# A change to a kernel

A Trainium2 kernel in raw Bass. Each change is traced through the code before it is run; then its result is given, and at the end why.

## The inputs

From the reference program:

~~~python
D_MODEL = 1024
BATCH = 1
SEQ = 256
DEPTH = 2
GRID_W = 64
CTX_LEN = 256
HEAD_DIM = 64
ROPE_PAIRS_PER_AXIS = HEAD_DIM // 4
ROPE_THETA = 10000.0
EPS = 1e-6
Q_BLOCK = 128
NA_HEADS = 8
WIN_ROWS = 8
WIN_COLS = 16
GQA_HEADS = 8
GQA_KV_HEADS = 2
NA_W = NA_HEADS * HEAD_DIM
GQA_Q_W = GQA_HEADS * HEAD_DIM
GQA_KV_W = GQA_KV_HEADS * HEAD_DIM
AB_SPLITS = [NA_W, 2 * NA_W, 3 * NA_W, 3 * NA_W + GQA_Q_W, 3 * NA_W + GQA_Q_W + GQA_KV_W]
AB_IN = 3 * NA_W + GQA_Q_W + 2 * GQA_KV_W
AB_OUT = NA_W + GQA_Q_W
DIFF_HEADS = D_MODEL // (2 * HEAD_DIM)
DIFF_W = DIFF_HEADS * 2 * HEAD_DIM
DIFF_IN = 3 * DIFF_W
N_EXPERTS = 64
TOP_K = 8
D_EXPERT = D_MODEL // 4
ROUTED_SCALE = 2.5
MOE_BLOCK = 128
N_EVEN = (DEPTH + 1) // 2
N_ODD = DEPTH // 2
kernel_name = 'hybrid_na_gqa_diffattn_moe_dit'
_drawn_inputs = setup_inputs
def setup_inputs(seed: int = 0) -> dict:
    key = jax.random.key(seed)
    keys = jax.random.split(key, 29)
    D, E, F = D_MODEL, N_EXPERTS, D_EXPERT
    def normal(i, shape, scale):
        return jax.random.normal(keys[i], shape, jnp.float32) * scale
    def gain(i, shape):
        return 1.0 + normal(i, shape, 0.05)
    return {
        'x': normal(0, (BATCH, SEQ, D), 1.0),
        'c': normal(1, (BATCH, D), 1.0),
        'ctx': normal(2, (BATCH, CTX_LEN, D), 1.0),
        'c_ctx': normal(3, (D,), 1.0),
        'ada_w': normal(4, (DEPTH, D, 6 * D), 0.5 * D ** -0.5),
        'ada_b': normal(5, (DEPTH, 6 * D), 0.02),
        'norm_mix': gain(6, (DEPTH, D)),
        'norm_ffn': gain(7, (DEPTH, D)),
        'ab_w_in': normal(8, (N_EVEN, D, AB_IN), D ** -0.5),
        'ab_w_out': normal(9, (N_EVEN, AB_OUT, D), AB_OUT ** -0.5),
        'na_rpb': normal(10, (N_EVEN, NA_HEADS, 2 * WIN_ROWS - 1, 2 * WIN_COLS - 1), 0.05),
        'gqa_q_gain': gain(11, (N_EVEN, HEAD_DIM)),
        'gqa_k_gain': gain(12, (N_EVEN, HEAD_DIM)),
        'diff_w_in': normal(13, (N_ODD, D, DIFF_IN), D ** -0.5),
        'diff_w_out': normal(14, (N_ODD, DIFF_W, D), DIFF_W ** -0.5),
        'diff_lq1': normal(15, (N_ODD, HEAD_DIM), 0.1),
        'diff_lk1': normal(16, (N_ODD, HEAD_DIM), 0.1),
        'diff_lq2': normal(17, (N_ODD, HEAD_DIM), 0.1),
        'diff_lk2': normal(18, (N_ODD, HEAD_DIM), 0.1),
        'diff_sub_gain': gain(19, (N_ODD, 2 * HEAD_DIM)),
        'router_w': normal(20, (DEPTH, D, E), D ** -0.5),
        'router_bias': normal(21, (DEPTH, E), 0.01),
        'expert_w_gate': normal(22, (DEPTH, E, D, F), D ** -0.5),
        'expert_w_up': normal(23, (DEPTH, E, D, F), D ** -0.5),
        'expert_w_down': normal(24, (DEPTH, E, F, D), F ** -0.5),
        'shared_w_gate': normal(25, (DEPTH, D, F), D ** -0.5),
        'shared_w_up': normal(26, (DEPTH, D, F), D ** -0.5),
        'shared_w_down': normal(27, (DEPTH, F, D), F ** -0.5),
        'final_norm': gain(28, (D,)),
    }
def setup_inputs(seed=0):
    import zlib
    import numpy as np
    out = dict(_drawn_inputs(seed))
    spreads = {}
    factors = {'na_rpb': 8.0,
     'gqa_q_gain': 5.254,
     'gqa_k_gain': 6.732,
     'diff_lk1': 2.781,
     'diff_lk2': 3.674,
     'diff_sub_gain': 3.006}
    for name, (base, spread) in spreads.items():
        noise = np.random.default_rng([zlib.crc32(name.encode()), seed]).standard_normal(out[name].shape)
        drawn = base * np.exp(spread * noise) if base else spread * noise
        out[name] = jnp.asarray(drawn.astype(out[name].dtype))
    for name, factor in factors.items():
        out[name] = (out[name] * factor).astype(out[name].dtype)
    return out
~~~

## The kernel

This version passes the check below. Parts that the changes do not touch are left out, as marked.

~~~python
from contextlib import ExitStack
import numpy as np
import concourse.bass as bass
from concourse import mybir
F32 = mybir.dt.float32
BF16 = mybir.dt.bfloat16
I32 = mybir.dt.int32
ALU = mybir.AluOpType
ACT = mybir.ActivationFunctionType
AX = mybir.AxisListType.X
P = 128
D = 1024
KD = D // P
CTX = 256
# ... lines 15 to 23 left out
DIFF_HEADS = 8
EPS = 1e-6
SCALE = HEAD ** -0.5
E = 64
# ... lines 28 to 34 left out
SLOTS = 128
BIG = 16384
# ... lines 37 to 51 left out
RING = 4
WEIGHT_RINGS = ((4, 5), (6, 5))
UNIT = 32
UNITS = SLOTS // UNIT
BATCH = 4
# ... lines 57 to 62 left out
        self.R = (len(units) + UNITS - 1) // UNITS
        self.U = self.R * UNITS
        self.units = units + [(-1, 0)] * (self.U - len(units))
        self.batches = (self.R + BATCH - 1) // BATCH
# ... lines 67 to 73 left out
        self.at = {rank: q for q, rank in enumerate(self.seq)}
# ... lines 75 to 100 left out
        places, at = {}, 0
# ... lines 102 to 145 left out
    for half in range(2):
# ... lines 147 to 175 left out
    for i, plan in enumerate(PLANS):
# ... lines 177 to 180 left out
        self.core, self.nc, self.name, self.sems = core, core.nc, name, []
# ... lines 182 to 188 left out
    def sem(self, name):
        s = self.sem_stack.enter_context(self.nc.semaphore(f"{self.name}_{name}"))
        self.sems.append(s)
        return s
    def pool_sem(self, name):
        return self.nc.alloc_semaphore(f"{self.name}_{name}")
# ... lines 195 to 206 left out
        self.eng, self.sem, self.n = eng, sem, 0
# ... lines 208 to 211 left out
BLOCK = 512
STREAM = 4
AB_FIRST = 3
HEAD_LO, HEAD_HI = 7, 10
# ... lines 216 to 266 left out
        self.ps = ctx.enter_context(nc.psum_tensor("ps", [P, 8, 512], F32))
# ... lines 268 to 270 left out
    def c(self, name):
        return self.const[:, CONST[name][0]:CONST[name][1]]
# ... lines 273 to 283 left out
        self.core, self.jobs, self.first = core, jobs, first
        self.sum_banks, self.col_banks = sum_banks, col_banks
        self.part = st.sb("part", [P, 2, BLOCK])
# ... lines 287 to 291 left out
        core, nc = self.core, self.core.nc
# ... lines 293 to 295 left out
        bank = self.sum_banks[n % len(self.sum_banks)]
# ... lines 297 to 302 left out
        core, nc = self.core, self.core.nc
# ... lines 304 to 306 left out
        bank = self.col_banks[n % len(self.col_banks)]
# ... lines 308 to 315 left out
    def dve_finish_layer(self, link, layer, mine=None):
        core, nc = self.core, self.core.nc
        per = BLOCK // P
        mine = mine or [b for l, b in self.jobs if l == layer]
        lo, hi = per * min(mine), per * (max(mine) + 1)
# ... lines 321 to 337 left out
        bank = self.sum_banks[n % len(self.sum_banks)]
# ... lines 339 to 348 left out
        self.core, self.jobs, self.first, self.bank = core, jobs, first, bank
        part = st.sb("part", [P, 2, BLOCK])
        self.part = [part[:, 0, :], part[:, 1, :]] + [rows[:, i * BLOCK:(i + 1) * BLOCK] for i in range(2, PARTS)]
# ... lines 352 to 358 left out
        self.sums, self.turns = 0, 0
        self.rows = {l: rows[:, i * BLOCK:(i + 1) * BLOCK] for i, l in enumerate(self.layers)}
    def pe_sums(self, pe, n):
        core, nc = self.core, self.core.nc
# ... lines 363 to 367 left out
        self.sums = n + 1
# ... lines 369 to 380 left out
        at = 8 * self.of[layer].index(n)
# ... lines 382 to 385 left out
    def pe_turn(self, pe, layer):
        core, nc = self.core, self.core.nc
        last, blocks = self.of[layer][-1], len(self.of[layer])
        self.turns += 1
        pe.wait_ge(self.part_ready, self.sums)
        for i in range(PARTS):
            pe.wait_ge(self.rows_in[i], 32 * ((last + PARTS - i) // PARTS))
        for j in range(4):
            mm = nc.tensor.matmul(core.ps[:, self.bank, 2 * blocks * j:2 * blocks * (j + 1)],
                                  self.rows[layer][0:8 * blocks, j * P:(j + 1) * P],
                                  core.c("fours")[0:8 * blocks, 0:2 * blocks], start=True, stop=True)
        mm.then_inc(self.layer_turned, 1)
    def dve_layer(self, dve, layer, link):
        at, blocks = self.layers.index(layer), len(self.of[layer])
        dve.wait_ge(self.layer_turned, at + 1)
        mine = [self.jobs[n][1] for n in self.of[layer]]
        turned = self.core.ps[:, self.bank, 0:8 * blocks].rearrange("p (j n s) -> p j n s", j=4, s=STREAMS)
        runs = [(i, next((m for m in range(i, blocks) if m + 1 == blocks or mine[m + 1] != mine[m] + 1)) + 1)
                for i in range(blocks) if i == 0 or mine[i] != mine[i - 1] + 1]
        for lo, hi in runs:
# ... lines 406 to 410 left out
        for lo, hi in runs:
# ... lines 412 to 414 left out
        core, nc = self.core, self.core.nc
# ... lines 416 to 437 left out
        self.core, self.tiles = core, tiles
# ... lines 439 to 458 left out
MOD_BLOCKS = 6 * D // BLOCK
MOD_FIRST = 2 * D // BLOCK
# ... lines 461 to 468 left out
        turned, taken = st.sem("turned"), [st.sem("taken_dve"), st.sem("taken_act")]
        mod_ready = st.sem("mod_ready")
        part = st.sb("part", [P, BLOCK])
# ... lines 472 to 560 left out
                nc.tensor.transpose(core.ps[:, 5, 0:P], rows[:], core.c("ident")).then_inc(rowsT, 1)
# ... lines 562 to 638 left out
        self.core, self.a, self.w = core, a, w
# ... lines 640 to 647 left out
        self.qk_ready, self.turned = st.sem("qk_ready"), st.sem("turned")
        self.taken = [st.sem("taken_dve"), st.sem("taken_act")]
# ... lines 650 to 669 left out
        core, nc = self.core, self.core.nc
        gain, sq, ss, sk, tmp, kdup = self.gain, self.sq, self.ss, self.sk, self.tmp, self.kdup
        q, k = self.w.qb, self.w.kvb[:, :, 0:GQA_KV * HEAD]
        link = Chain(dve, self.own)
# ... lines 674 to 704 left out
    def pe_turn(self, pe):
        nc = self.core.nc
        pe.wait_ge(self.qk_ready, 1)
        for n, (kind, c) in enumerate(self.ITEMS):
            for t in range(TILES):
                src = self.w.qb[:, t, c * P:(c + 1) * P] if kind == "q" else \
                    self.kdup[:, t, c].rearrange("p u d -> p (u d)")
                mm = nc.tensor.transpose(self.core.ps[:, n, t * P:(t + 1) * P], src, self.core.c("ident"))
            mm.then_inc(self.turned, 1)
# ... lines 714 to 721 left out
        summed, taken = st.sem("summed"), st.sem("taken")
# ... lines 723 to 798 left out
        turned, pT_ready, summed, out_done = st.sem("turned"), st.sem("pT_ready"), st.sem("summed"), st.sem("out_done")
# ... lines 800 to 802 left out
        rest = LateModulation(core, st, [(0, b) for b in range(MOD_FIRST, MOD_BLOCKS)] + [(1, b) for b in range(MOD_BLOCKS) if not HEAD_LO <= b < HEAD_HI],
                              core.stream.start["ada_rest"], 7, core.pool[:, 3, :])
# ... lines 805 to 970 left out
def project_out(core, layer, which_w, tiles, oT_at, r, sw, heads=None):
    nc = core.nc
    streams = sorted({t // 2 for t in tiles})
    NT, NS = len(tiles), len(streams)
    LAST = NT - 1
    ffn_gate = r.ffn_gate
    with Stage(core, f"out{layer}") as st:
# ... lines 978 to 985 left out
        turned, h_dve, h_act = st.sem("turned"), st.sem("h_dve"), st.sem("h_act")
# ... lines 987 to 1005 left out
        with nc.Block() as block:
# ... lines 1007 to 1017 left out
            def _(pe):
# ... lines 1019 to 1050 left out
                def raw_turn(half):
# ... lines 1052 to 1055 left out
                    for k in range(4):
                        at = (4 * half + k) * P
                        mm = nc.tensor.transpose(core.ps[:, 6 + half, k * P:(k + 1) * P],
                                                 core.x[:, tiles[LAST], at:at + P], core.c("ident"))
# ... lines 1060 to 1222 left out
        NT = len(tiles)
        self.out = out
        self.layer, self.plan, self.tiles = layer, PLANS[layer], tiles
# ... lines 1226 to 1236 left out
    def wait_scattered(self, eng):
        eng.wait_ge(self.scattered[0], 16 * ((self.plan.R + 1) // 2))
        eng.wait_ge(self.scattered[1], 16 * (self.plan.R // 2))
# ... lines 1240 to 1248 left out
def feed_forward(core, r, sw, final_norm):
    nc = core.nc
    plan, layer, tiles = r.plan, r.layer, r.tiles
    U, R, W = plan.U, plan.R, plan.W
    GU, DR = plan.gu_ring, plan.d_ring
    NT, t0 = len(tiles), tiles[0]
# ... lines 1255 to 1257 left out
    last = r.out is not None
    XS = RING - 1 if last else RING
    with Stage(core, f"ffn{layer}") as st:
# ... lines 1261 to 1278 left out
        place, place_u = st.sb("place", [P, NT, E]), st.sb("place_u", [P, NT, U])
# ... lines 1280 to 1282 left out
        onehot = st.sb("onehot", [P, NT, BATCH * UNITS, UNIT], BF16)
        chosen = st.sb("chosen", [P, BATCH, 16])
        part = st.sb("part", [P, 3, BATCH])
        gate = st.sb("gate", [P, plan.batches * BATCH])
# ... lines 1287 to 1292 stand in the diff
        shared_wgu = sw.wgu[:].rearrange("p k g f -> p (k g f)")
        if GU == STREAM:
            y = shared_wgu[:, 0:2 * D].rearrange("p (i d) -> p i d", i=2)
# ... lines 1296 to 1301 stand in the diff
            back_hot = sw.rw[:].rearrange("p k e -> p (k e)").rearrange("p (i c) -> p i c", i=2)
# ... lines 1303 to 1316 left out
        r.slots = wgu
# ... lines 1318 to 1321 left out
        counted, vg_ready, vg_turned, vgT_ready = (st.sem(n) for n in ("counted", "vg_ready", "vg_turned", "vgT_ready"))
# ... lines 1323 to 1338 stand in the diff
        hid_turned, hidT_ready = st.sem("hid_turned"), st.sem("hidT_ready")
        down0_ready, down1_ready = st.sem("down0_ready"), st.sem("down1_ready")
        y0_ready, y1_ready = st.sem("y0_ready"), st.sem("y1_ready")
        fb_free, fb_placed, fb_place, fb_w_in, fb_hot_ready, fb_summed, fb_index = (
            st.sem(n) for n in ("fb_free", "fb_placed", "fb_place", "fb_w_in", "fb_hot_ready", "fb_summed", "fb_index"))
        fb_x_turned, fb_xT_ready, fb_gu_ready, fb_silu_ready, fb_hid_ready = (
# ... lines 1345 to 1351 stand in the diff
        back_bank = lambda n: (1, 6)[n % 2]
        sh_bank = lambda i: 4 if i % 2 == 0 else 6 if last else 2
        gu_bank = lambda n: 0 if last else n % 2
        down_bank = lambda half: 1 if last else 2 + half
        x_bank = lambda half: 2 if last else 4 + half
        hid_bank, (info_bank, info_at) = (3, (3, F)) if last else (6, (7, 0))
        fb_x_bank, fb_place_bank, fb_hid_bank, (fb_info_bank, fb_info_at) = (2, 1, 1, (1, F)) if last else (4, 4, 6, (7, 0))
# ... lines 1359 to 1379 left out
        def pe_shared_gate_up(pe, i, lo=0, hi=KD):
            if i >= 2:
                pe.wait_ge(sh_hid, i - 1)
            for k in range(lo, hi):
                mm = nc.tensor.matmul(core.ps[:, i % 2, :], h(k, i), sw.wgu[:, k].rearrange("p g f -> p (g f)"),
                                      start=k == 0, stop=k == KD - 1)
            if hi == KD:
                mm.then_inc(sh_gu, 1)
# ... lines 1388 to 1392 left out
        def dve_shared_hidden(dve, i):
# ... lines 1394 to 1396 left out
            nc.vector.tensor_tensor(hid[:, i % 2, :], sg[:, i % 2, :], core.ps[:, i % 2, F:2 * F],
                                    ALU.mult).then_inc(sh_hid, 1)
        def pe_shared_turn(pe, i):
            pe.wait_ge(sh_hid, i + 1)
            if i == 0:
                pe.wait_ge(taken, 2 * NT)
            else:
                pe.wait_ge(sh_hidT, i)
            for k in range(KF):
                mm = nc.tensor.transpose(core.ps[:, 6, k * P:(k + 1) * P], hid[:, i % 2, k * P:(k + 1) * P],
                                         core.c("ident"))
# ... lines 1408 to 1413 left out
        def pe_shared_down(pe, i):
            pe.wait_ge(sh_hidT, i + 1)
            if i == 0:
                pe.wait_ge(wd_in, 16)
                pe.wait_ge(g_taken, NT // 2)
            elif i == 1:
                pe.wait_ge(scratch_free, 1)
                pe.wait_ge(sums_used, 1)
            else:
# ... lines 1423 to 1441 left out
        def wd_at(s, half, k):
            at = k * D + half * 512
# ... lines 1444 to 1447 left out
        def sp_gate_up_halves(sp, q):
            sp.wait_ge(gu_ready, plan.last(q - GU) + 1)
            e = r.expert(sp, q)
            for lo, sem in ((0, half_in[SPLIT.index(q)]), (HALF_K, gu_in[q % GU])):
                for i, src in enumerate((r.gate_src, r.up_src)):
                    sp.dma_start(wgu[q % GU][:, i, lo:lo + HALF_K], r.of(src, e)[:, lo:lo + HALF_K]).then_inc(sem, 16)
        def sp_gate_up(sp, q):
# ... lines 1455 to 1457 left out
            if q >= GU:
                sp.wait_ge(gu_ready, plan.last(q - GU) + 1)
# ... lines 1460 to 1462 left out
        def sp_down(sp, q):
            if q >= DR:
                sp.wait_ge(down1_ready, plan.last(q - DR) + 1)
            elif q < 2:
                sp.wait_ge(scratch_free, 1)
# ... lines 1468 to 1472 left out
        def pool_gather(pool, n, last_row):
            s = n % XS
            if n >= XS:
                pool.wait_ge(xb_turned, n - XS + 1)
            pool.wait_ge(index_ready, n // BATCH + 1)
            pool.sem_inc(gathers, 1)
            pool.indirect_dma_start(out=xs[:, s, :], out_offset=None, in_=r.h_rows,
                                    in_offset=bass.IndirectOffsetOnAxis(ap=index[:, n, 0:1], axis=0),
                                    bounds_check=last_row, oob_is_err=False).then_inc(gathered[s], 16)
        def pool_scatter(pool, n, last_out):
            pool.wait_ge(y0_ready, n + 1)
            pool.wait_ge(y1_ready, n + 1)
            pool.sem_inc(scatters, 1)
            pool.indirect_dma_start(out=r.y_rows, out_offset=bass.IndirectOffsetOnAxis(ap=index[:, n, 1:2], axis=0),
                                    in_=y[:, n % 2, :], in_offset=None, bounds_check=last_out,
                                    oob_is_err=False).then_inc(scattered[n % 2], 16)
        def dve_hot(dve, b):
# ... lines 1490 to 1495 stand in the diff
                                    core.c("iota")[:, 0:UNIT].rearrange("p (t u o) -> p t u o", t=1, u=1)
                                    .to_broadcast([P, NT, n, UNIT]), ALU.is_equal).then_inc(hot_ready, 1)
        def pe_info(pe, b):
            pe.wait_ge(hot_ready, b + 1)
            if b >= 1:
                pe.wait_ge(index_ready, b)
            for m, n in enumerate(plan.batch_rounds(b)):
                for i in range(NT):
                    at = info_at + 18 * m
                    mm = nc.tensor.matmul(core.ps[:, info_bank, at:at + 18],
                                          onehot[:, i, m * UNITS:(m + 1) * UNITS, :].rearrange("p u s -> p (u s)"),
                                          slot_info[:, i, n, :], start=i == 0, stop=i == NT - 1)
            mm.then_inc(info_sum, 1)
        def dve_info(dve, b, link):
            m = len(plan.batch_rounds(b))
            lo, hi = b * BATCH, b * BATCH + m
# ... lines 1512 to 1526 stand in the diff
        def pe_turn(pe, n, half):
            s = n % XS
            if half == 0:
                pe.wait_ge(gathered[s], 16 * (n // XS) + 16)
            if last and half == 1:
                pe.wait_ge(xa_ready, n + 1)
            elif n >= 1:
                pe.wait_ge(xb_ready if last else (xa_ready, xb_ready)[half], n)
            for k in range(4 * half, 4 * half + 4):
# ... lines 1536 to 1545 stand in the diff
            act.wait_ge(xb_turned, n + 1)
            if n >= 2:
                act.wait_ge(gu_ready, n - 1)
            nc.scalar.copy(xT[:, n % 2, 4:8, :].rearrange("p k c -> p (k c)"),
                           core.ps[:, x_bank(1), :]).then_inc(xb_ready, 1)
        def pe_gate_up(pe, n):
# ... lines 1552 to 1556 left out
            pe.wait_ge(xa_ready, n + 1)
            pe.wait_ge(xb_ready, n + 1)
# ... lines 1559 to 1587 left out
                mm = nc.tensor.transpose(core.ps[:, hid_bank, k * P:(k + 1) * P], hid[:, n % 2, k:F:KF], core.c("ident"))
# ... lines 1589 to 1595 left out
        def pe_down(pe, n, half):
# ... lines 1597 to 1604 left out
            for k in range(KF):
                for q, lo, width in plan.tiles(n):
                    mm = nc.tensor.matmul(core.ps[lo:lo + width, down_bank(half), :], hidT[:, n % 2, k, lo:lo + width],
                                          wd_at(q % DR, half, k), start=k == 0, stop=k == KF - 1,
                                          skip_group_check=True, tile_position=(0, lo))
# ... lines 1610 to 1615 left out
        def pe_residual(pe):
            pe.wait_ge(sh_added, NT)
            for i in range(NT):
                for half in range(2):
                    nc.tensor.matmul(core.ps[:, sum_bank(i, half), :], core.c("ident"),
                                     core.x[:, tiles[i], half * 512:(half + 1) * 512], start=True, stop=False,
                                     skip_group_check=True)
        def pe_sum(pe, n, lo=0, hi=2 * NT):
# ... lines 1624 to 1628 left out
            for half, i in [(m // NT, m % NT) for m in range(lo, hi)]:
                mm = nc.tensor.matmul(core.ps[:, sum_bank(i, half), :], back_hot[:, n % 2, i * P:(i + 1) * P],
                                      y[:, n % 2, half * 512:(half + 1) * 512], start=False, stop=n == R - 1,
                                      skip_group_check=True)
# ... lines 1633 to 1706 left out
        def fb_pe_place(pe):
            pe.wait_ge(fb_free, 1)
# ... lines 1709 to 1714 left out
        def fb_dve_place(dve, link):
            if last:
                dve.wait_ge(summed, R - 1 + 2 * NT)
                dve.sem_inc(fb_free, 1)
# ... lines 1719 to 1725 left out
        def fb_sp(sp, b, e, n):
            sp.wait_ge(fb_free, n + 1)
            for dst, src in ((wgu[STREAM - 1][:, 0, :], r.gate_src), (wgu[STREAM - 1][:, 1, :], r.up_src), (wd[0], r.down_src)):
                sp.dma_start(dst, r.of(src, e)).then_inc(fb_w_in, 16)
        def fb_pool(pool, b, e, n, last_row, last_out):
            pool.wait_ge(fb_index, n + 1)
            pool.sem_inc(gathers, 1)
# ... lines 1733 to 1740 stand in the diff
                                    in_=y[:, 0, :], in_offset=None, bounds_check=last_out,
                                    oob_is_err=False).then_inc(fb_out, 16)
            pool.wait_ge(fb_out, 16 * n + 16)
            pool.sem_inc(fb_free, 1)
        def fb_dve(dve, b, e, n, link):
            dve.wait_ge(fb_free, n + 1)
            slots = core.c("iota")[:, bass.ds(b * SLOTS, SLOTS)]
            for i in range(NT):
                nc.vector.tensor_scalar(fb_hot[:, i, :], slots, place[:, i, bass.ds(e, 1)], None, ALU.is_equal)
                for c in range(2):
# ... lines 1751 to 1756 stand in the diff
            dve.wait_ge(own, link.n + 2 * n + 1)
            nc.vector.scalar_tensor_tensor(out=fb_sum[:, 3:4], in0=fb_sum[:, 2:3], scalar=float(TOP_K),
                                           in1=fb_sum[:, 0:1], op0=ALU.mult, op1=ALU.add).then_inc(own, 1)
            dve.wait_ge(own, link.n + 2 * n + 2)
            nc.vector.tensor_scalar(fb_sum[:, 4:5], fb_sum[:, 2:3], float(BIG), None, ALU.add)
            nc.vector.tensor_scalar(fb_at[:, 0:1], fb_sum[:, 2:3], float(BIG), None, ALU.add)
# ... lines 1763 to 1765 left out
            nc.vector.tensor_copy(xT[:, 0].rearrange("p (h k) c -> p h (k c)", h=2),
                                  core.ps[:, fb_x_bank:fb_x_bank + 2, :]).then_inc(fb_xT_ready, 1)
# ... lines 1768 to 1780 left out
            nc.vector.tensor_scalar(back_hot[:, 0, :], core.c("iota")[:, 0:T], fb_sum[:, 4:5], None,
                                    ALU.is_equal).then_inc(fb_back, 1)
            dve.wait_ge(fb_back_sum, n + 1)
            dve.sem_inc(fb_free, 1)
# ... lines 1785 to 1787 left out
        def fb_pe(pe, b, e, n):
            pe.wait_ge(fb_hot_ready, n + 1)
# ... lines 1790 to 1799 stand in the diff
            w = wgu[STREAM - 1].rearrange("p i (k f) -> p k i f", f=F)
# ... lines 1801 to 1805 left out
                mm = nc.tensor.transpose(core.ps[:, fb_hid_bank, k * P:(k + 1) * P], hid[:, 0, k:F:KF], core.c("ident"))
# ... lines 1807 to 1813 left out
            if last:
                pe.wait_ge(fb_y_ready, n + 1)
                pe.wait_ge(fb_back, n + 1)
                for i in range(NT):
                    for half in range(2):
                        mm = nc.tensor.matmul(core.ps[:, sum_bank(i, half), :], back_hot[:, 0, i * P:(i + 1) * P],
                                              y[:, 0, half * 512:(half + 1) * 512], start=False, stop=True,
                                              skip_group_check=True)
                mm.then_inc(fb_back_sum, 1)
        bias_in, wgu_in, wd_in = sw.bias_in, sw.wgu_in, sw.wd_in
        with nc.Block(no_gpsimd_drain=True) as block:
            @block.sync
            def _(sp):
# ... lines 1827 to 1840 left out
                if not last:
                    for n in range(core.stream.start["ada1_head"], core.stream.end["ada1_head"]):
                        slot = n % STREAM
                        sp.wait_ge(gu_ready, plan.last(E - GU + (slot - E) % GU) + 1)
                        core.stream.feed(sp, n + 1, core.stream.start["ada1_head"])
                if last:
                    sp.wait_ge(xb_turned, R)
# ... lines 1848 to 1854 left out
                    sp.wait_ge(stored, 16 * NT)
# ... lines 1856 to 1864 stand in the diff
                pool_gather(pool, 1, last_row)
                over = overflow(pool)
# ... lines 1867 to 1876 stand in the diff
                act_last_rows(act)
                act_last_take(act)
                act.wait_ge(vg_turned, 1)
                nc.scalar.copy(vgT[:], core.ps[:, 6, 0:NT * P]).then_inc(vgT_ready, 1)
                for b in range(NT // 2):
                    act.wait_ge(g_ready, b + 1)
                    nc.scalar.copy(gates_u[:, 2 * b:2 * b + 2, :].rearrange("p t u -> p (t u)"),
# ... lines 1884 to 1889 stand in the diff
                    if half == 1:
                        act.wait_ge(taken, n + 1)
                        act.dma_start(r.h_rows[i * P:(i + 1) * P, :], hrow[:, i, :]).then_inc(rows_out, 16)
# ... lines 1893 to 1904 left out
                further(act, over, None, lambda b, e, n: fb_act(act, b, e, n),
                        (lambda: act.wait_ge(fb_free, NT * E + 1)) if last else None)
# ... lines 1907 to 1915 left out
            def _(dve):
# ... lines 1917 to 1957 left out
                nc.vector.tensor_scalar(hits[0:E], core.c("ident")[0:E, 0:E], one[0:E, 2:3], None,
                                        ALU.mult).then_inc(capd_ready, 1)
# ... lines 1960 to 1980 left out
                for c in range(3):
# ... lines 1982 to 1984 left out
                    if c < 2:
# ... lines 1986 to 1991 stand in the diff
                for b in range(pairs):
# ... lines 1993 to 1998 left out
                nc.vector.tensor_tensor(place_u[:], work_u[:], base, ALU.subtract).then_inc(scratch_free, 1)
                dve.wait_ge(scratch_free, 1)
# ... lines 2001 to 2010 left out
                nc.vector.tensor_tensor(hits[:], core.ps[:, 7, 256:256 + E], caps[:], ALU.subtract).then_inc(sums_used, 1)
                dve.wait_ge(sums_used, 1)
                link(nc.vector.tensor_reduce(one[:, 0:1], hits[:], AX, ALU.max))
# ... lines 2014 to 2020 stand in the diff
                        dve_shared_take(dve, i + 2)
# ... lines 2022 to 2031 stand in the diff
                        dve_take_hidden(dve, n)
                    if n + 1 < R:
                        dve_take_x(dve, n + 1)
                    if not last:
# ... lines 2036 to 2041 stand in the diff
                        dve_info(dve, b, link)
                if not last:
                    dve_y(dve, R - 1)
# ... lines 2045 to 2058 left out
            def _(pe):
                pe.wait_ge(wgu_in, 32)
                part = 4 if NT > 2 else 1
# ... lines 2062 to 2083 left out
                pe.wait_ge(vgT_ready, 1)
# ... lines 2085 to 2089 left out
                for i in range(NT):
                    mm = nc.tensor.matmul(core.ps[:, g_bank(i), (i % 2) * U:(i % 2 + 1) * U], vgT[E:P, i * P:(i + 1) * P],
                                          pm[E:P, 0:U], start=True, stop=True)
                    if i % 2 == 1:
                        mm.then_inc(g_ready, 1)
                pe_shared_gate_up(pe, 0, part)
                for n, (i, half) in enumerate(back):
                    if n >= 2:
                        pe.wait_ge(taken, n - 1)
                    for k in range(4):
                        mm = nc.tensor.transpose(core.ps[:, back_bank(n), k * P:(k + 1) * P], h(4 * half + k, i),
                                                 core.c("ident"))
                    mm.then_inc(turned, 1)
                pe.wait_ge(taken, 2 * NT - 1)
                pe_shared_gate_up(pe, 1)
                pe.wait_ge(mask_u_ready, 1)
                for i in range(NT):
                    for j in range(i + 1):
                        mm = nc.tensor.matmul(core.ps[:, v_bank(i), (i % 2) * U:(i % 2 + 1) * U],
# ... lines 2109 to 2118 left out
                pe_info(pe, 0)
# ... lines 2120 to 2126 stand in the diff
                    pe_shared_down(pe, i)
                    if i + 2 < NT:
                        pe_shared_turn(pe, i + 2)
# ... lines 2130 to 2136 stand in the diff
                            pe_residual(pe)
                        if n == R - 1:
# ... lines 2139 to 2144 left out
                            continue
                        if n >= 1:
                            pe_sum(pe, n - 1, 0, 2)
                        if ahead:
# ... lines 2149 to 2162 stand in the diff
                        pe_info(pe, b)
                    if n + 1 < R:
                        pe_turn(pe, n + 1, 0)
                    pe_turn_hidden(pe, n)
                    if n + 1 < R:
# ... lines 2168 to 2174 left out
def combine_project(core, a, r, w):
    nc = core.nc
    COLS = BLOCK
# ... lines 2178 to 2181 left out
    with Stage(core, "mix1") as st:
# ... lines 2183 to 2191 left out
        turned, h_dve, h_act = st.sem("turned"), st.sem("h_dve"), st.sem("h_act")
# ... lines 2193 to 2208 left out
        with nc.Block() as block:
# ... lines 2210 to 2268 left out
            def _(dve):
# ... lines 2270 to 2325 left out
                for m, (t, b) in enumerate(q_items):
                    n = items.index((t, b))
                    dve.wait_ge(summed, n + 1)
                    part = w.q[:, t - 2, (b - kv) * COLS:(b - kv + 1) * COLS]
# ... lines 2330 to 2369 left out
        self.core, self.w, self.t, self.banks = core, w, t, banks
        self.rs = st.sb(f"head_rs{t}", [P, 3, DIFF_HEADS])
        self.rows = core.pool[:, 4, t * D:(t + 1) * D]
        self.var_ready, self.root_ready, self.inverse, self.rows_ready, self.turned = (
            st.sem(f"head_{n}{t}") for n in ("var", "root", "inverse", "rows", "turned"))
        self.taken = [st.sem(f"head_taken{t}_{half}") for half in range(2)]
# ... lines 2376 to 2387 left out
        for half in range(2):
# ... lines 2389 to 2392 left out
    def pe_turn(self, pe):
        nc = self.core.nc
        for half in range(2):
            pe.wait_ge(self.rows_ready, half + 1)
            for i in range(4):
                at = (4 * half + i) * P
                mm = nc.tensor.transpose(self.core.ps[:, self.banks[half], i * P:(i + 1) * P], self.rows[:, at:at + P],
                                         self.core.c("ident"))
            mm.then_inc(self.turned, 1)
# ... lines 2402 to 2411 left out
        self.core.nc.scalar.activation(out, src, ACT.Copy, scale=self.w.gain[:, 0:1]).then_inc(self.taken[half], 1)
    def wait_taken(self, eng):
        for half in range(2):
# ... lines 2415 to 2431 left out
        parts = [("q", 0, 0), ("k", 0), ("k", 1), ("k", 2), ("k", 3), ("q", 0, 1), ("k", 4), ("k", 5), ("k", 6), ("k", 7),
                 ("q", 1, 0), ("q", 1, 1)]
# ... lines 2434 to 2491 left out
                        mm = nc.tensor.transpose(core.ps[:, part_bank(m), i * P:(i + 1) * P], src, core.c("ident"))
# ... lines 2493 to 2637 left out
        core = Core(nc, ctx, a)
# ... lines 2639 to 2674 left out
~~~

## The check

Each version is built for the chip and then run in the instruction-level simulator with its race detector on. The run must end, and the outputs must be finite and agree with the reference within bounds. A version can fail by a data race, a semaphore race, a deadlock, NaN or inf, wrong values, a read of memory that it has not written, or a refusal by the build. The simulator fills memory that was never written with NaN and refuses most reads of bytes that still belong to an earlier tile. The race detector takes semaphore waits and drains, with what follows from them, as order. Queue order serves between TensorE's matmuls and transposes, except in the row-tile case below; on another engine it does not order a compute instruction's write after an earlier compute instruction's read, whatever the distance. It also counts as data races, when nothing orders them, two engines on one PSUM bank and 32-partition quadrant, reads included; two matmuls from different row tiles of one tiling mode into one bank and quadrant; and two Pool instructions in which different Q7 cores both read or both write the same 16 partitions, the cores being counted from each operand's start partition. A wait on an engine's compute instruction covers its earlier compute instructions. Most reads of SBUF or PSUM bytes last written under another tensor's name are refused, padding included.

## Change 1, to the kernel above

~~~diff
--- before.py
+++ after.py
@@ -1287,6 +1287,10 @@
         index = st.sb("index", [P, plan.batches * BATCH, 2], I32)
         own_slots = st.sb("own_slots", [P, 16])
         xs = core.piece(2, 2)
+        if last:
+            parts = core.pool[:, 2:4, :].rearrange("p i c -> p (i c)").bitcast(BF16)[:, 0:3 * NT * D]
+            parts = parts.rearrange("p (b i k c) -> p b i k c", b=3, i=NT, k=KD)
+            rest = core.pool[:, 4, 0:D].rearrange("p (i c) -> p i c", i=2)
         xT = core.pool[:, 4, :].rearrange("p (i k c) -> p i k c", i=2, k=KD)
         sg, hid = st.sb("sg", [P, 2, F]), st.sb("hid", [P, 2, F])
         hidT = st.sb("hidT", [P, 2, KF, SLOTS])
@@ -1296,6 +1300,9 @@
         else:
             y = core.x[:, 0:2, :]
         fb_hot = shared_wgu[:, 2 * D:2 * D + NT * SLOTS].rearrange("p (t c) -> p t c", t=NT)
+        if last:
+            at = 2 * D + NT * SLOTS
+            fb_hot16 = shared_wgu[:, at:at + NT * SLOTS // 2].bitcast(BF16).rearrange("p (t c) -> p t c", t=NT)
         fb_info, fb_sum, fb_at = st.sb("fb_info", [P, NT, 3]), st.sb("fb_sum", [P, 5]), st.sb("fb_at", [P, 2], I32)
         if last:
             tok = st.sb("tok", [P, plan.batches * BATCH])
@@ -1323,16 +1330,22 @@
         pm_ready, v_ready, g_ready, g_taken = (st.sem(n) for n in ("pm_ready", "v_ready", "g_ready", "g_taken"))
         eid_sum, eid_ready, capd_ready, cap_sum = (st.sem(n) for n in ("eid_sum", "eid_ready", "capd_ready", "cap_sum"))
         mask_u_ready, placed_u, scratch_free = (st.sem(n) for n in ("mask_u_ready", "placed_u", "scratch_free"))
-        turned, taken, rows_out = st.sem("turned"), st.sem("taken"), st.sem("rows_out")
+        turned, taken = st.sem("turned"), st.sem("taken")
+        if last:
+            rest1, cast1, parts_ready = st.sem("rest1"), st.sem("cast1"), st.sem("parts_ready")
+        else:
+            rows_out = st.sem("rows_out")
         sh_gu, sh_silu, sh_hid, sh_turned, sh_hidT, sh_down, sh_scaled = (
             st.sem(n) for n in ("sh_gu", "sh_silu", "sh_hid", "sh_turned", "sh_hidT", "sh_down", "sh_scaled"))
         sh_added = st.sem("sh_added")
         d_in = [st.sem(f"d_in{i}") for i in range(DR)]
         gu_in = r.gu_in
-        gathered = [st.pool_sem(f"gathered{i}") for i in range(RING)]
+        if not last:
+            gathered = [st.pool_sem(f"gathered{i}") for i in range(RING)]
         if not last:
             r.scattered = scattered = [st.pool_sem(f"scattered{i}") for i in range(2)]
-        gathers, scatters = st.sem("gathers"), st.sem("scatters")
+        if not last:
+            gathers, scatters = st.sem("gathers"), st.sem("scatters")
         hot_ready, info_sum, index_ready, own = (st.sem(n) for n in ("hot_ready", "info_sum", "index_ready", "own"))
         xa_turned, xb_turned, xa_ready, xb_ready = (st.sem(n) for n in ("xa_turned", "xb_turned", "xa_ready", "xb_ready"))
         gu_ready, silu_ready, hid_ready = st.sem("gu_ready"), st.sem("silu_ready"), st.sem("hid_ready")
@@ -1345,7 +1358,8 @@
             st.sem(n) for n in ("fb_x_turned", "fb_xT_ready", "fb_gu_ready", "fb_silu_ready", "fb_hid_ready"))
         fb_hid_turned, fb_hidT_ready, fb_down_ready, fb_y_ready = (
             st.sem(n) for n in ("fb_hid_turned", "fb_hidT_ready", "fb_down_ready", "fb_y_ready"))
-        fb_in, fb_out = st.pool_sem("fb_in"), st.pool_sem("fb_out")
+        if not last:
+            fb_in, fb_out = st.pool_sem("fb_in"), st.pool_sem("fb_out")
         fb_back, fb_back_sum = st.sem("fb_back"), st.sem("fb_back_sum")
         v_bank, g_bank = (lambda i: 2 + i // 2), (lambda i: 4 + i // 2)
         back = [(i, half) for i in range(NT) for half in range(2)]
@@ -1490,6 +1504,8 @@
             n = len(plan.batch_rounds(b)) * UNITS
             if b >= 1:
                 dve.wait_ge(info_sum, b)
+                if last:
+                    dve.wait_ge(xb_turned, b * BATCH)
             where = place_u[:, :, b * BATCH * UNITS:b * BATCH * UNITS + n]
             nc.vector.tensor_tensor(onehot[:, :, 0:n, :],
                                     where.rearrange("p t (u o) -> p t u o", o=1).to_broadcast([P, NT, n, UNIT]),
@@ -1512,15 +1528,18 @@
             dve.wait_ge(info_sum, b + 1)
             sums = core.ps[:, info_bank, info_at:info_at + 18 * m].rearrange("p (m c) -> p m c", c=18)
             mine = own_slots[:].rearrange("p (o c) -> p o c", o=1).to_broadcast([P, m, 16])
-            nc.vector.tensor_reduce(part[:, 0, 0:m], sums[:, :, 16:18], AX, ALU.add)
+            ins = nc.vector.tensor_reduce(part[:, 0, 0:m], sums[:, :, 16:18], AX, ALU.add)
+            if last:
+                link(ins)
             link(nc.vector.tensor_tensor(chosen[:, 0:m, :], sums[:, :, 0:16], mine, ALU.mult))
             by_seg = chosen[:, 0:m, :].rearrange("p m (s c) -> p m s c", c=4)
             nc.vector.tensor_reduce(gate[:, lo:hi], by_seg[:, :, :, 0:3], mybir.AxisListType.XY, ALU.add)
+            if last:
+                nc.vector.tensor_scalar(tok[:, lo:hi], part[:, 0, 0:m], float(BIG), None, ALU.add).then_inc(index_ready, 1)
+                return
             link(nc.vector.tensor_reduce(part[:, 1, 0:m], by_seg[:, :, :, 3], AX, ALU.add))
             link(nc.vector.scalar_tensor_tensor(out=part[:, 2, 0:m], in0=part[:, 0, 0:m], scalar=float(TOP_K),
                                                 in1=part[:, 1, 0:m], op0=ALU.mult, op1=ALU.add))
-            if last:
-                nc.vector.tensor_scalar(tok[:, lo:hi], part[:, 0, 0:m], float(BIG), None, ALU.add)
             nc.vector.tensor_scalar(index[:, lo:hi, 0], part[:, 0, 0:m], float(BIG), None, ALU.add)
             nc.vector.tensor_scalar(index[:, lo:hi, 1], part[:, 2, 0:m], float(TOP_K * BIG), None,
                                     ALU.add).then_inc(index_ready, 1)
@@ -1536,10 +1555,49 @@
                 mm = nc.tensor.transpose(core.ps[:, x_bank(half), (k % 4) * P:(k % 4 + 1) * P], xs[:, s, k:D:KD],
                                          core.c("ident"))
             mm.then_inc((xa_turned, xb_turned)[half], 1)
+        def split_view(t):
+            return t.rearrange("p (c k) -> p c k", k=KD)
+        def part_view(b, n):
+            i, half = back[n]
+            return parts[:, b, i].rearrange("p k c -> p c k")[:, 64 * half:64 * half + 64, :]
+        def act_split(act, n):
+            act.wait_ge(turned, n + 1)
+            nc.scalar.copy(part_view(0, n), split_view(core.ps[:, back_bank(n), :])).then_inc(taken, 1)
+            act.wait_ge(rest1, n + 1)
+            nc.scalar.copy(part_view(1, n), split_view(rest[:, n % 2, :])).then_inc(cast1, 1)
+        def dve_split(dve, n):
+            dve.wait_ge(taken, n + 1)
+            if n >= 2:
+                dve.wait_ge(parts_ready, n - 1)
+            nc.vector.tensor_tensor(split_view(rest[:, n % 2, :]), split_view(core.ps[:, back_bank(n), :]), part_view(0, n),
+                                    ALU.subtract).then_inc(rest1, 1)
+        def dve_split_end(dve, n):
+            dve.wait_ge(cast1, n + 1)
+            nc.vector.tensor_tensor(part_view(2, n), split_view(rest[:, n % 2, :]), part_view(1, n),
+                                    ALU.subtract).then_inc(parts_ready, 1)
+        def pe_make_x(pe, n, half):
+            if n == 0:
+                pe.wait_ge(parts_ready, 2 * NT)
+                pe.wait_ge(scratch_free, 1)
+            pe.wait_ge(hot_ready, n // BATCH + 1)
+            if half == 1:
+                pe.wait_ge(xa_ready, n + 1)
+            elif n >= 1:
+                pe.wait_ge(xb_ready, n)
+            m = n % BATCH * UNITS
+            for k in range(4 * half, 4 * half + 4):
+                for i in range(NT):
+                    hot = onehot[:, i, m:m + UNITS, :].rearrange("p u s -> p (u s)")
+                    for b in range(3):
+                        mm = nc.tensor.matmul(core.ps[:, x_bank(half), (k % 4) * P:(k % 4 + 1) * P], parts[:, b, i, k, :], hot,
+                                              start=i == 0 and b == 0, stop=i == NT - 1 and b == 2, skip_group_check=True)
+            mm.then_inc((xa_turned, xb_turned)[half], 1)
         def dve_take_x(dve, n):
             dve.wait_ge(xa_turned, n + 1)
             if n >= 2:
                 dve.wait_ge(gu_ready, n - 1)
+            if n == 0 and last:
+                dve.wait_ge(parts_ready, 2 * NT)
             nc.vector.tensor_copy(xT[:, n % 2, 0:4, :].rearrange("p k c -> p (k c)"),
                                   core.ps[:, x_bank(0), :]).then_inc(xa_ready, 1)
         def act_take_x(act, n):
@@ -1733,8 +1791,6 @@
             pool.indirect_dma_start(out=xs[:, 0, :], out_offset=None, in_=r.h_rows,
                                     in_offset=bass.IndirectOffsetOnAxis(ap=fb_at[:, 0:1], axis=0),
                                     bounds_check=last_row, oob_is_err=False).then_inc(fb_in, 16)
-            if last:
-                return
             pool.wait_ge(fb_y_ready, n + 1)
             pool.sem_inc(scatters, 1)
             pool.indirect_dma_start(out=r.y_rows, out_offset=bass.IndirectOffsetOnAxis(ap=fb_at[:, 1:2], axis=0),
@@ -1751,6 +1807,8 @@
                     nc.vector.tensor_copy(fb_info[:, i, c:c + 1], vg[:, i, c, bass.ds(e, 1)])
                 ins = nc.vector.tensor_scalar(fb_info[:, i, 2:3], core.c("tok_lo"), core.c("tok_hi")[:, i:i + 1], None,
                                               ALU.add)
+                if last:
+                    nc.vector.tensor_scalar(fb_hot16[:, i, :], slots, place[:, i, bass.ds(e, 1)], None, ALU.is_equal)
             ins.then_inc(fb_hot_ready, 1)
             dve.wait_ge(fb_summed, n + 1)
             nc.vector.tensor_copy(fb_sum[:, 0:3], core.ps[:, fb_info_bank, fb_info_at:fb_info_at + 3]).then_inc(own, 1)
@@ -1790,10 +1848,19 @@
             for i in range(NT):
                 mm = nc.tensor.matmul(core.ps[:, fb_info_bank, fb_info_at:fb_info_at + 3], fb_hot[:, i, :], fb_info[:, i, :], start=i == 0, stop=i == NT - 1)
             mm.then_inc(fb_summed, 1)
-            pe.wait_ge(fb_in, 16 * n + 16)
-            for k in range(KD):
-                mm = nc.tensor.transpose(core.ps[:, fb_x_bank + k // 4, (k % 4) * P:(k % 4 + 1) * P], xs[:, 0, k:D:KD],
-                                         core.c("ident"))
+            if last:
+                for k in range(KD):
+                    for i in range(NT):
+                        for part_of in range(3):
+                            mm = nc.tensor.matmul(core.ps[:, fb_x_bank + k // 4, (k % 4) * P:(k % 4 + 1) * P],
+                                                  parts[:, part_of, i, k, :], fb_hot16[:, i, :],
+                                                  start=i == 0 and part_of == 0, stop=i == NT - 1 and part_of == 2,
+                                                  skip_group_check=True)
+            else:
+                pe.wait_ge(fb_in, 16 * n + 16)
+                for k in range(KD):
+                    mm = nc.tensor.transpose(core.ps[:, fb_x_bank + k // 4, (k % 4) * P:(k % 4 + 1) * P], xs[:, 0, k:D:KD],
+                                             core.c("ident"))
             mm.then_inc(fb_x_turned, 1)
             pe.wait_ge(fb_xT_ready, n + 1)
             pe.wait_ge(fb_w_in, 48 * n + 48)
@@ -1856,9 +1923,10 @@
             @block.gpsimd
             def _(pool):
                 def free():
-                    if not last:
-                        r.wait_scattered(pool)
-                        pool.sem_inc(fb_free, 1)
+                    r.wait_scattered(pool)
+                    pool.sem_inc(fb_free, 1)
+                if last:
+                    return
                 last_row, last_out = pool.to_reg(T - 1), pool.to_reg(T * TOP_K - 1)
                 pool.wait_ge(rows_out, 16 * NT)
                 pool_gather(pool, 0, last_row)
@@ -1867,10 +1935,9 @@
                 for n in range(R):
                     if n + 2 < R:
                         pool_gather(pool, n + 2, last_row)
-                    if n >= 1 and not last:
+                    if n >= 1:
                         pool_scatter(pool, n - 1, last_out)
-                if not last:
-                    pool_scatter(pool, R - 1, last_out)
+                pool_scatter(pool, R - 1, last_out)
                 further(pool, over, free, lambda b, e, n: fb_pool(pool, b, e, n, last_row, last_out))
             @block.scalar
             def _(act):
@@ -1884,6 +1951,9 @@
                                    core.ps[:, g_bank(2 * b), 0:2 * U]).then_inc(g_taken, 1)
                 act_shared_silu(act, 0)
                 for n, (i, half) in enumerate(back):
+                    if last:
+                        act_split(act, n)
+                        continue
                     act.wait_ge(turned, n + 1)
                     nc.scalar.copy(hrow[:, i, half * 512:(half + 1) * 512],
                                    core.ps[:, back_bank(n), :]).then_inc(taken, 1)
@@ -1986,6 +2056,10 @@
                         for i in range(NT):
                             ins = nc.vector.tensor_tensor(g[i], g[i], cell[i][:, :, :, c], ALU.subtract)
                         link(ins)
+                if last:
+                    for n in range(2 * NT):
+                        dve_split(dve, n)
+                        dve_split_end(dve, n)
                 dve_shared_hidden(dve, 0)
                 dve_shared_hidden(dve, 1)
                 dve.wait_ge(placed_u, 1)
@@ -2014,7 +2088,7 @@
                 link(nc.vector.tensor_scalar(one[:, 1:2], one[:, 0:1], 0.0, None, ALU.max))
                 nc.vector.tensor_copy(longest[:], one[:, 1:2]).then_inc(longest_ready, 1)
                 for i in range(NT):
-                    if i == NT - 1:
+                    if i == (0 if last else NT - 1):
                         dve_take_x(dve, 0)
                     dve_shared_add(dve, i)
                     if i + 2 < NT:
@@ -2022,10 +2096,10 @@
                 over = overflow(dve)
                 for n in range(R):
                     b = n // BATCH + 1
-                    ahead = n % BATCH == 0 and b < plan.batches
+                    ahead = n % BATCH == (BATCH - 1 if last else 0) and b < plan.batches
                     if n >= 1 and not last:
                         dve_y(dve, n - 1)
-                    if ahead:
+                    if ahead and not last:
                         dve_hot(dve, b)
                     dve_hidden(dve, n)
                     if last:
@@ -2036,6 +2110,8 @@
                         dve_take_hidden(dve, n)
                     if last:
                         dve_gated_y(dve, n, 0)
+                        if n % BATCH == BATCH - 2 and b < plan.batches:
+                            dve_hot(dve, b)
                         dve_back_hot(dve, n)
                         dve_gated_y(dve, n, 1)
                     if ahead:
@@ -2120,7 +2196,9 @@
                 if NT > 2:
                     pe_shared_gate_up(pe, 3)
                 for i in range(NT):
-                    if i == NT - 1:
+                    if last:
+                        pe_make_x(pe, 0, i)
+                    elif i == NT - 1:
                         pe.wait_ge(sh_scaled, NT - 1)
                         pe_turn(pe, 0, 0)
                         pe_turn(pe, 0, 1)
@@ -2130,7 +2208,7 @@
                 over = overflow(pe)
                 for n in range(R):
                     b = n // BATCH + 1
-                    ahead = n % BATCH == 0 and b < plan.batches
+                    ahead = n % BATCH == (BATCH - 1 if last else 0) and b < plan.batches
                     pe_gate_up(pe, n)
                     if last:
                         if n == 1:
@@ -2149,14 +2227,14 @@
                             pe_info(pe, b)
                         pe_turn_hidden(pe, n)
                         if n + 1 < R:
-                            pe_turn(pe, n + 1, 0)
+                            pe_make_x(pe, n + 1, 0)
                         if n >= 1:
                             pe_sum(pe, n - 1, 2, 3)
                         pe_down(pe, n, 0)
                         if n >= 1:
                             pe_sum(pe, n - 1, 3)
                         if n + 1 < R:
-                            pe_turn(pe, n + 1, 1)
+                            pe_make_x(pe, n + 1, 1)
                         pe_down(pe, n, 1)
                         continue
                     if ahead:
~~~

### Trace

1. The hunks in order.
   - Views, `last` only: `parts` is `core.pool[:, 2:4]` as BF16, 3·NT·D elements. `rest` is `core.pool[:, 4, 0:D]` as two halves of 512 fp32. `fb_hot16` lies in `shared_wgu` behind `fb_hot`.
   - Semaphores: `rest1`, `cast1` and `parts_ready` are new. `rows_out`, `gathered`, `gathers`, `scatters`, `fb_in` and `fb_out` now exist only when not `last`.
   - `dve_hot` gains a wait on `xb_turned`. `dve_info` links its first reduce and returns early when `last`, with `tok` raising `index_ready`.
   - New functions: `split_view`, `part_view`, `act_split`, `dve_split`, `dve_split_end`, `pe_make_x`. `dve_take_x(0)` gains a wait on `parts_ready`.
   - The `fb_*` functions: no gather when `last`, matmuls from `parts` and `fb_hot16` instead.
   - The Pool block returns at once when `last`.
   - The ACT loop over `back` calls `act_split`. DVE calls the split pairs before `dve_shared_hidden(0)`.
   - `dve_take_x(0)` moves to i = 0. `ahead` moves to n % 4 == 3 and `dve_hot` to n % 4 == 2. PE calls `pe_make_x` in place of `pe_turn`.

2. Sizes, with NT = 2 in the last layer (the preamble of PE calls `pe_make_x(pe, 0, i)` for i in range(NT) as its two halves). The view `xT` shows a pool row of 2·8·128 = 2048 fp32. Rows 2 and 3 give 8192 BF16, and `parts` takes 3·2·1024 = 6144, so it fits. `rest` takes fp32 0..1023 of row 4. `fb_hot16` takes 2304..2431 of the 4096 fp32 of `shared_wgu`, 256 BF16 elements, which matches [2, 128].

3. Is the channel order right? `pe_turn` took `xs[:, s, k:D:KD]`, so output partition c holds channel 8c + k. `split_view` cuts 512 channels into (c=64, k=8), and `part_view` addresses `parts[.., k, 64*half + c]`, channel 512·half + 8c + k. These agree. The matmul contracts over tokens: `parts[:, b, i, k, :]` is [128 tokens, 128 channels] and `hot` is [128 tokens, 128 slots]. Both operands are BF16. Three BF16 parts carry the fp32 value, so precision holds.

4. Accumulation in `pe_make_x`: per 128-column region there is one start at i=0, b=0, followed by five adds, and the next region opens after the former has closed. A later start clears bits and not data, as the Trainium skill's PSUM page says, so the finished regions stay intact.

5. Does `rest` collide with `xT[:, 0]`, which is the same bytes? `dve_take_x(0)` waits `parts_ready` 4. `act_take_x(0)` follows `xb_turned` 1, which follows `xa_ready` 1, which follows that DVE wait. This alias is ordered.

6. Reuse of `rest` slot 0 by n = 2: `dve_split(2)` waits `parts_ready` 1, raised by `dve_split_end(0)`, which had waited `cast1` 1, so ACT's read of `rest` 0 is finished. The DVE read in `dve_split_end(0)` is covered by the same increment. No gap there.

7. The PSUM banks of the split remain. `back_bank(n)` is `(1, 6)[n % 2]`, and `back` has four items. PE runs `if n >= 2: pe.wait_ge(taken, n - 1)` and then four transposes into `back_bank(n)`. Before the change the only reader of the turned data was ACT's copy, which raised `taken`. Now two engines read it:
   - ACT: `nc.scalar.copy(part_view(0, n), split_view(core.ps[:, back_bank(n), :])).then_inc(taken, 1)`.
   - DVE: `dve.wait_ge(taken, n + 1)`, then `tensor_tensor(... split_view(core.ps[:, back_bank(n), :]), part_view(0, n), ALU.subtract).then_inc(rest1, 1)`.

8. By hand. At n = 0 PE fills bank 1, `turned` = 1, ACT copies, `taken` = 1. That value releases DVE's `dve_split(0)`, which reads bank 1. The same value releases PE's n = 2, which waits `taken` 1 and writes bank 1. Neither waits for the other.
   - At n = 1 and 3, does ACT's order help? ACT's copy of n = 1 comes after `act.wait_ge(rest1, 1)`, so `taken` 2 implies that DVE has read item 0. It says nothing of item 1. PE's n = 3 waits `taken` 2 and writes bank 6, while `dve_split(1)` is released by the same `taken` 2 and reads bank 6.
   - Both reuses are therefore one step short.

9. Could another PE wait before n = 2 cover the DVE read? The PE lines run without a gap from the `vgT` matmuls through `pe_shared_gate_up(pe, 0, part)` to this loop, and the loop holds no wait except `taken`. The wait `taken` 2·NT − 1 comes after the loop. DVE raises `rest1`, and PE never waits on it; `parts_ready` is first awaited in `pe_make_x(0, ...)`, later. ACT's `turned` wait does not point back to PE. Nothing orders the pair.

10. Is the overlap real in time? DVE reaches `dve_split(0)` only after its count loop, while PE needs only ACT's first copy. PE may overwrite bank 1 before DVE subtracts, giving wrong remainders for item 0. The detector needs no such timing. The PSUM page also forbids two engines on one bank and quadrant at once.

11. Deadlock check: PE's `taken` 3 needs ACT's copy of n = 2, which needs `rest1` 2 from DVE. `dve_split` stands ahead of `dve_shared_hidden(1)`, which needs the gate-up behind that PE wait, so this chain moves. DVE's waits before the splits are partly left out.

12. Hot tiles: `dve_hot(1)` at n = 2 waits `xb_turned` 4, that is `pe_make_x(3, 1)`, issued in PE's round 2. It needs `xa_ready` 4 from `dve_take_x(3)`, which DVE issues before `dve_gated_y(2, 0)`. `pe_info(1)` at n = 3 then finds `hot_ready` 2. No cycle shows.

13. Pool's early return: the printed waits on `gathered`, `fb_in` and `rows_out` go with it when `last`, and `fb_free` is raised by DVE. Whether scratch of the placement work lies in pool rows 2 to 4 before `scratch_free` is in left-out lines.

14. Weighing: most of the rework closes, but banks 1 and 6 are rewritten by PE on a semaphore that marks only ACT's read. The unordered pair exists on every schedule and occurs early in the last layer's `feed_forward`, ahead of any value comparison. The forecast is a data race on PSUM between PE's transpose for n = 2 and DVE's subtract for n = 0.

Verdict before the run: it fails with a data race (chance of passing: 4 in 100).

### Result

The version failed with a data race.

~~~text
PsumBankConflict: PSUM bank conflict (core 0): PE WRITE(ps) and the earlier DVE READ(ps) both use PSUM bank 1, partitions 0-31, and nothing orders them: the earlier instruction is DVE instruction #1093 and engine PE is only synchronized with DVE instructions through #1066.
Prior Instruction I-14073 : DVE TensorTensor wait:S[ffn1_taken]>=1 out=[dt.float32@pool_set+8192:[[10240, 128], [1, 512]]] in=[dt.float32@ps_set+512:[[4096, 128], [1, 512]], dt.bfloat16@pool_set+8192:[[20480, 128], [1, 64], [128, 8]]] op=AluOpType.subtract  update:S[ffn1_rest1]++1
Current Instruction I-14811 :  PE Matmult wait:S[ffn1_taken]>=1 out=[dt.float32@ps_set+512:[[4096, 128], [1, 128]]] in=[dt.float32@const_set:[[1263, 128], [1, 128]], dt.float32@hT_set+384:[[4096, 128], [1, 128]]] start_tensor_calc=True stop_tensor_calc=True is_transpose=True tile_size=(128, 128) tile_position=(0, 0) 
~~~

## Trying a fix

Step 8 found it: at n = 2, `ffn1_taken` >= 1 releases PE's bank 1 write beside DVE's subtract #1093; PE's order reaches #1066. `rest1` supplies it. `pe_shared_gate_up(pe, 1)` on bank 1 repeats it; `fb_hot_ready` likewise misses the final `fb_hot16` write.

~~~diff
--- before.py
+++ after.py
@@ -1809,5 +1809,5 @@
                                               ALU.add)
                 if last:
-                    nc.vector.tensor_scalar(fb_hot16[:, i, :], slots, place[:, i, bass.ds(e, 1)], None, ALU.is_equal)
+                    ins = nc.vector.tensor_scalar(fb_hot16[:, i, :], slots, place[:, i, bass.ds(e, 1)], None, ALU.is_equal)
             ins.then_inc(fb_hot_ready, 1)
             dve.wait_ge(fb_summed, n + 1)
@@ -2172,10 +2172,10 @@
                 for n, (i, half) in enumerate(back):
                     if n >= 2:
-                        pe.wait_ge(taken, n - 1)
+                        pe.wait_ge(rest1 if last else taken, n - 1)
                     for k in range(4):
                         mm = nc.tensor.transpose(core.ps[:, back_bank(n), k * P:(k + 1) * P], h(4 * half + k, i),
                                                  core.c("ident"))
                     mm.then_inc(turned, 1)
-                pe.wait_ge(taken, 2 * NT - 1)
+                pe.wait_ge(rest1 if last else taken, 2 * NT - 1)
                 pe_shared_gate_up(pe, 1)
                 pe.wait_ge(mask_u_ready, 1)
~~~

`rest1` at n - 1 follows both ACT's copy and DVE's subtract of item n - 2, so banks 1 and 6 are free; `rest1` 3 frees bank 1 for the shared matmul. The next bank 6 write waits `sh_hid` 1, which lies behind all splits. PE's n = 3 already needed `rest1` 1 through ACT, so no new cycle shows. Pool-row reuse in left-out lines remains the main risk. Chance of passing: 77 in 100.

The patched version passed the check.

The pass confirms that `rest1` orders the reported pair; the patched version was not run on a chip. The patch cures the fault, giving up the overlap of PE's third turn with DVE's subtract for item 0. No run tested the `gate_up` and `fb_hot16` hunks alone, and the output does not show whether the overflow path ran. "The next bank 6 write" rests partly on left-out lines.

## Why change 1 failed

Every access to one PSUM bank and quadrant by two engines must be ordered, reads included: the check states this, and so does the Trainium skill's PSUM page. Before the change `taken` was enough, because ACT's copy was the turned data's only printed reader. A chip can be harmed: PE may overwrite data before DVE subtracts it, and a simultaneous access raises a collision error and can return wrong data.

The trace in hindsight. Steps 7 to 9 decided it: two readers of one bank, with `taken` marking the end of only the first read.

Step 8 lists two reuses and omits a third: `pe_shared_gate_up(pe, 1)` writes bank 1 after `taken` 2·2 − 1 = 3, the value that also releases `dve_split(2)`. The trace also passes over `fb_hot_ready`, raised before the last `fb_hot16` write. The first run reported neither of these, nor the bank 6 reuse (n = 3 against item 1), which is likely a race too.

The later pass agrees, for the simulator, with the orders found in steps 5 and 12, whose lines the patched version keeps. It does not settle step 11 as written, since the patch changes the PE waits of that chain, though the patched chain ends. On the scratch question of step 13 it speaks only for the paths that ran.

To carry over. When a second engine begins to read a PSUM bank and quadrant, check every later write to that bank and quadrant: it must be ordered after every reader, not just the first one that signals. The two readers must be ordered against each other as well.
